# A change to a kernel

A Trainium2 kernel in raw Bass. Each change is traced through the code before it is run; then its result is given, and at the end why.

## The inputs

From the reference program:

~~~python
D_MODEL = 1024
BATCH = 1
SEQ = 512
DEPTH = 2
DEC_BATCH = 8
DEC_SEQ = 16
PAST_LEN = 512
CHUNK = 64
N_EVEN = (DEPTH + 1) // 2
N_ODD = DEPTH // 2
HEAD_DIM = 64
MIX_WIDTH = D_MODEL
FOX_WIDTH = MIX_WIDTH // 2
FOX_HEADS = FOX_WIDTH // HEAD_DIM
RW_WIDTH = MIX_WIDTH - FOX_WIDTH
RW_HEADS = RW_WIDTH // HEAD_DIM
W_LORA = 64
A_LORA = 64
G_LORA = 128
FOX_COLS = 3 * FOX_WIDTH + FOX_HEADS
RW_OFF_W = 3 * RW_WIDTH
RW_OFF_A = RW_OFF_W + W_LORA
RW_OFF_G = RW_OFF_A + A_LORA
RW_COLS = RW_OFF_G + G_LORA
EVEN_IN = FOX_COLS + RW_COLS
Q_BLOCK = 128
GM_CHUNK = 128
GM_GROUPS = 8
GM_WIDTH = D_MODEL
GM_GDIM = GM_WIDTH // GM_GROUPS
D_FF = 2816
FFN_RES_SCALE = 0.5
RMS_EPS = 1e-6
LN_EPS = 1e-5
GN_EPS = 64e-5
kernel_name = 'fox_rwkv7_gmlp_streaming_step'
~~~

The reference program's inputs, by name, type and shape:

~~~text
x_prompt: float32 [1, 512, 1024]
x_sample: float32 [8, 16, 1024]
cache_fox_k: float32 [1, 8, 512, 8, 64]
cache_fox_v: float32 [1, 8, 512, 8, 64]
cache_fox_logf: float32 [1, 8, 512, 8]
state_rwkv: float32 [1, 8, 8, 64, 64]
state_rwkv_shift: float32 [1, 8, 1, 1792]
norm_g: float32 [2, 6, 1024]
ffn_w_in: float32 [2, 2, 1024, 5632]
ffn_w_out: float32 [2, 2, 2816, 1024]
even_w_in: float32 [1, 1024, 3336]
fox_bf: float32 [1, 8]
rw_mu: float32 [1, 1792]
rw_w0: float32 [1, 512]
rw_w2: float32 [1, 64, 512]
rw_a0: float32 [1, 512]
rw_a2: float32 [1, 64, 512]
rw_g2: float32 [1, 128, 512]
rw_kk: float32 [1, 512]
rw_ka: float32 [1, 512]
rw_rk: float32 [1, 8, 64]
rw_ln_g: float32 [1, 512]
rw_ln_b: float32 [1, 512]
even_w_out: float32 [1, 1024, 1024]
gm_w_in: float32 [1, 1024, 2048]
gm_ln_g: float32 [1, 1024]
gm_ln_b: float32 [1, 1024]
gm_w_s: float32 [1, 8, 128, 128]
gm_b_s: float32 [1, 8, 128]
gm_w_out: float32 [1, 1024, 1024]
~~~

## The kernel

This version passes the check below. Parts that the changes do not touch are left out, as marked.

~~~python
import math
from contextlib import ExitStack
import concourse.bass as bass
from concourse import mybir
F32 = mybir.dt.float32
F32R = mybir.dt.float32r
ALU = mybir.AluOpType
ACT = mybir.ActivationFunctionType
AX = mybir.AxisListType.X
P = 128
D = 1024
KD = D // P
SEQ = 512
NSEQ, NEW = 8, 16
TT = SEQ // P + NSEQ * NEW // P
TOK = TT * P
HALF = TOK // 2
D_FF = 2816
FF_CHUNKS = 2
FF_K = D_FF // P // FF_CHUNKS
OUT_N = D // 512
# ... lines 22 to 24 left out
RMS_EPS = 1e-6
LN_EPS = 1e-5
# ... lines 27 to 33 stand in the diff
ATT = {"tri_ones": 512, "tri_streams": P, "causal": P, "sel8": FOXH, "minus_ones": P,
       "minus_heads": P}
def columns(table):
    at, out = 0, {}
    for name, n in table.items():
        out[name] = slice(at, at + n)
# ... lines 40 to 90 left out
def before(stage, what):
    total = 0
    for name, counts in STAGES.items():
        if name == stage:
            return total
        total += counts[what]
    raise KeyError(stage)
def build(nc, io):
    ctx = ExitStack()
    with ctx:
        def sb(name, shape, dt=F32):
            return ctx.enter_context(nc.sbuf_tensor(name, shape, dt))
        def sem(name):
            return ctx.enter_context(nc.semaphore(name))
        x = sb("x", [P, TT, D])
        y = sb("y", [P, TT, D])
        act_hi = sb("act_hi", [P, KD, TOK], F32R)
        act_lo = sb("act_lo", [P, KD, TOK], F32R)
# ... lines 109 to 111 left out
        row_raw = [sb(f"row_raw{i}", [P, 512]) for i in range(2)]
        row_hi = [sb(f"row_hi{i}", [P, 512], F32R) for i in range(2)]
        row_lo = [sb(f"row_lo{i}", [P, 512], F32R) for i in range(2)]
        norm_buf = sb("norm_buf", [P, 4 * D])
        g_post, g_pre = norm_buf[:, 0:D], norm_buf[:, D:2 * D]
        squares = [norm_buf[:, 2 * D:3 * D], norm_buf[:, 3 * D:4 * D]]
        xn_buf = sb("xn_buf", [P, 2 * D])
        xn = [xn_buf[:, 0:D], xn_buf[:, D:2 * D]]
        stat = sb("stat", [P, 8, TT])
        ident = sb("ident", [P, P])
        ones = sb("ones", [P, P])
        warm = sb("warm", [P, 1])
        eps = sb("eps", [P, 4])
        with ExitStack() as ffn:
            hid_hi = ffn.enter_context(nc.sbuf_tensor("hid_hi", [P, FF_K, TOK], F32R))
# ... lines 127 to 132 stand in the diff
            rw = eb("rw", [P, 14, 1 + TOK])
            last_cols = eb("last_cols", [P, 14, 9])
            logf = eb("logf", [P, TT, FOXH])
            with ExitStack() as fox:
                def fb(name, shape, dt=F32):
                    return fox.enter_context(nc.sbuf_tensor(name, shape, dt))
# ... lines 139 to 154 left out
            with ExitStack() as wkv:
                def wb(name, shape, dt=F32):
                    return wkv.enter_context(nc.sbuf_tensor(name, shape, dt))
# ... lines 158 to 171 left out
        with ExitStack() as odd:
            def ob(name, shape):
                return odd.enter_context(nc.sbuf_tensor(name, shape, F32))
# ... lines 175 to 220 left out
        ps = ctx.enter_context(nc.psum_tensor("ps", [P, 8, 512], F32))
        s_x = [sem(f"x{t}_loaded") for t in range(TT)]
        s_const = sem("constants_set")
# ... lines 224 to 231 left out
        s_row_hi = sem("row_hi_written")
        s_row_lo = sem("row_lo_written")
# ... lines 234 to 252 stand in the diff
        s_c, s_ch, s_qrow0 = sem("c_summed"), sem("c_by_head"), sem("q_rows_cleared")
        s_qp, s_vp, s_mx, s_rs = (sem(n) for n in ("q_pair_set", "v_pair_set", "row_max", "row_sum_inverse"))
# ... lines 255 to 284 left out
        def sp_row(sp, i, base, half_base, src):
            sp.wait_ge(s_row_lo, base + i + 1)
            sp.dma_start(row_raw[i % 2][:, :], src).then_inc(s_row_raw[i % 2], 16)
        def act_split_pair(act, c, n):
            act.wait_ge(s_pair_raw[c], (n + 1) * 16)
            act.wait_ge(s_pair_mm[c], n + 1)
            act.activation(pair_hi[c][:, :, :], pair_raw[c][:, :, :], ACT.Copy).then_inc(s_pair_hi[c], 1)
        def dve_split_pair(dve, c, n):
# ... lines 293 to 305 stand in the diff
                pe.wait_ge(s_pair_lo[c], n + 2)
                pe.wait_ge(s_pair_read[c], n + 1)
                for k in range(KD):
                    for w, a in ((pair_hi, act_hi), (pair_hi, act_lo), (pair_lo, act_hi)):
                        for h in range(2):
                            mm = pe.matmul(ps[:, 2 * c + h, 0:HALF], w[c][:, k, :],
                                           a[:, k, h * HALF:(h + 1) * HALF],
# ... lines 313 to 324 stand in the diff
                            mm = pe.matmul(ps[:, 2 * c + h, 0:HALF], w[c][:, k, :],
                                           a[:, k, h * HALF:(h + 1) * HALF],
                                           start=(k == 0 and w is pair_hi and a is act_hi),
# ... lines 328 to 342 stand in the diff
                        if k == 0 and g % 2 == 0 and t == 0:
# ... lines 344 to 371 stand in the diff
                    before(stage, 1) // 2 + c * (OUT_N * FF_K // 2), before(stage, 2) + c * OUT_N)
        LOAD_AHEAD, SPLIT_AHEAD = 8, 4
        def first_pair_of(stage, c=0):
            n = before(stage, 0) + c * FF_K
            if stage == "even_in":
                src = lambda half: ew_in[:, :, half * P:(half + 1) * P]
# ... lines 378 to 384 left out
        def sp_ffn(sp, f, load_next):
            w_in = io["ffn_w_in"][f // 2, f % 2].rearrange("(k p) n -> p k n", p=P)
            w_out = io["ffn_w_out"][f // 2, f % 2]
            for c in range(FF_CHUNKS):
                n0, r0, h0, _ = ffn_counts(f"ffn{f}", c)
                with sp.Fori(1, FF_K) as j:
                    sp_pair(sp, n0 + j, lambda half: w_in[:, :, bass.ds((c * FF_K + j) * P + half * D_FF, P)])
                for i in range(OUT_N * FF_K):
                    n, k = i // FF_K, i % FF_K
# ... lines 394 to 417 stand in the diff
                    act.activation(silu[:, :, :], wide(0), ACT.Silu).then_inc(s_pair_read[0], 1)
                    if not last:
                        act_split_pair(act, 0, n0 + j + 1)
                    act.wait_ge(s_pair_read[1], n0 + j + 2)
# ... lines 422 to 429 stand in the diff
                act_split_row(act, 1, r0, h0)
# ... lines 431 to 440 stand in the diff
                    if not last:
                        dve_split_pair(dve, 0, n0 + j + 1)
                    dve.wait_ge(s_pair_mm[1], n0 + j + 2)
                    dve.wait_ge(s_pair_read[0], n0 + j + 2)
                    dve.wait_ge(s_hid_lo, hb + j + 1)
                    dve.tensor_tensor(hid[:, :, :], silu[:, :, :], wide(2), ALU.mult).then_inc(s_pair_read[1], 1)
                    dve.wait_ge(s_hid_hi, hb + j + 1)
                    dve.tensor_tensor(halves(hid_lo, j), hid[:, :, :], halves(hid_hi, j).bitcast(F32),
# ... lines 449 to 456 stand in the diff
                dve_split_row(dve, 1, r0)
                tile(FF_K - 1, True)
# ... lines 459 to 487 stand in the diff
                    act.wait_ge(s_sq[0], n)
                    act.activation(squares[0][:, 512:D], y[:, s, 512:D], ACT.Square,
                                   accum_out=stat[:, 6, s:s + 1]).then_inc(s_sq[0], 1)
                    act.wait_ge(s_sq[0], n + 1)
# ... lines 492 to 532 stand in the diff
                    dve.reciprocal(stat[:, 5, t:t + 1], stat[:, 4, t:t + 1]).then_inc(s_rc[1], 1)
                    dve.wait_ge(s_rc[1], n + 1)
                    dve.wait_ge(s_gpre, 16 * (m + 1))
                    if n >= 2:
# ... lines 537 to 584 stand in the diff
                if m:
                    sp.wait_ge(s_xn, 5 * m)
                sp.dma_start(g_pre[:, :], io["norm_g"][layer, 2 * i:2 * i + 1, :].broadcast_to([P, D]))\
                  .then_inc(s_gpre, 16)
        NQK, NRW = 4, 7
        ew_in = io["even_w_in"][0].rearrange("(k p) n -> p k n", p=P)
        def sp_even_in(sp):
            n0, r0, h0 = before("even_in", 0), before("even_in", 1), before("even_in", 1) // 2
            sp.wait_ge(s_xn, 10)
# ... lines 594 to 596 left out
            with sp.Fori(1, NQK) as j:
                sp_pair(sp, n0 + j, lambda c: ew_in[:, :, bass.ds(j * 256 + c * P, P)])
            with sp.Fori(0, NRW) as j:
                sp_pair(sp, n0 + NQK + j, lambda c: ew_in[:, :, bass.ds(j * 256 + c * P + FOXC, P)])
            for k in range(KD):
# ... lines 602 to 608 stand in the diff
            for h in range(2):
                cols = slice(h * HALF, (h + 1) * HALF)
                for k in range(KD):
                    for w, a in ((f_hi, act_hi), (f_hi, act_lo), (f_lo, act_hi)):
                        mm = pe.matmul(ps[0:FOXH, 6 + h, 0:HALF], w[:, k, :], a[:, k, cols],
                                       start=(k == 0 and w is f_hi and a is act_hi),
# ... lines 615 to 626 left out
        def act_even_in(act):
            n0, r0, h0 = before("even_in", 0), before("even_in", 1), before("even_in", 1) // 2
            act.wait_ge(s_f_raw, 32)
            act.activation(f_hi[:, :, :], f_raw[:, :, :], ACT.Copy).then_inc(s_f_hi, 1)
            def tile(n, dst, last):
                act.wait_ge(s_pair_mm[0], n + 2)
                act.activation(dst, wide(0), ACT.Copy).then_inc(s_pair_read[0], 1)
# ... lines 634 to 745 left out
        def after(n, lag=0):
# ... lines 747 to 914 left out
            def products(i, slot):
                b = 2 * i + slot
                pe.wait_ge(s_ptr2, after(b))
                pe.wait_ge(s_vc[slot], 16 * i + 16)
                pe.wait_ge(s_ol2, after(b, 1))
                for p in range(4):
                    for k in range(5):
                        v = v_cache[slot][:, k, p * P:(p + 1) * P] if k < 4 else vtok[:, 4, p * P:(p + 1) * P]
                        mm = pe.matmul(ps[:, 0, p * 32:p * 32 + 32], v, prob_t2[:, k * P + p * 32:k * P + p * 32 + 32],
                                       start=(k == 0), stop=(k == 4))
                mm.then_inc(s_o2, 1)
# ... lines 926 to 942 left out
        def products(h):
            return ps[64 * h:64 * h + 64, 0, 0:P].rearrange("p (a c) -> p a c", c=32)[:, :, NEW * h:NEW * h + NEW]
# ... lines 945 to 1018 left out
        F4 = lambda a: a.rearrange("p (k c) -> p k c", k=4)
# ... lines 1020 to 1037 left out
        def stepper(eng, signal, steps, kind):
            names = steps["streams" if kind == "streams" else "prompt"]
            at = [0]
            def to(place):
                if kind == "ahead" and place > at[0]:
                    eng.wait_ge(signal, at[0] + 1)
                    eng.sem_inc(signal, place - at[0])
# ... lines 1045 to 1051 left out
        def sp_rwkv(sp):
# ... lines 1053 to 1070 left out
            for h in range(2):
                sp.dma_start(state_raw[64 * h:64 * h + 64, :, 64 * h:64 * h + 64],
# ... lines 1073 to 1080 stand in the diff
                store(sp, io["rs_s"][0].rearrange("s (p h) v k -> h v (s p) k", h=2)[h],
                      state_raw[64 * h:64 * h + 64, :, 64 * h:64 * h + 64])
        def pe_rwkv_setup(pe):
# ... lines 1084 to 1086 left out
            pe.transpose(ps[:, 0, 128:240], shift_rows[:, :], ident[0:112, 0:112]).then_inc(s_par, 1)
        def act_rwkv_setup(act):
            act.wait_ge(s_par, 1)
            act.activation(par[:, :], ps[:, 0, 0:34], ACT.Copy)
            act.activation(shift[:, :], ps[:, 0, 128:240], ACT.Copy).then_inc(s_par, 1)
# ... lines 1092 to 1143 left out
        def dve_decay_ahead(dve, N, step, streams):
            D, A, E, L = N
# ... lines 1146 to 1228 left out
        def dve_rwkv_tile(dve, tile, streams, to_streams):
            D, A, E, L = tile_counts(tile, streams)
# ... lines 1231 to 1382 left out
        def pool_rwkv_tile(pool, tile, streams, to_streams):
            D, A, E, L = tile_counts(tile, streams)
# ... lines 1385 to 1400 left out
        def pe_rwkv_tile(pe, tile, streams, to_streams):
            D, A, E, L = tile_counts(tile, streams)
# ... lines 1403 to 1555 left out
        def rwkv(eng, tile):
# ... lines 1557 to 1559 left out
            tile(eng, 4, True, False)
        def sp_mixer_out(sp, stage, w, load_next, first=0, last=OUT_N * KD):
            r0 = before(stage, 1)
            for i in range(first, last):
                n, k = i // KD, i % KD
# ... lines 1565 to 1577 stand in the diff
            def evict(g, t):
                wait_output(dve, g, t, KD, r0, g0)
                bank = (ODD_BANKS if g % 2 else EVEN_BANKS)[t]
# ... lines 1581 to 1589 stand in the diff
        gm_in = io["gm_w_in"][0]
        def sp_gmlp(sp):
            n0, r0, g0 = (before("gm_in", i) for i in range(3))
            w = gm_in.rearrange("(k p) n -> p k n", p=P)
            sp.wait_ge(s_evict, g0 * TT + 1)
# ... lines 1595 to 1604 left out
            with sp.Fori(1, N_GPAIR) as j:
                sp_pair(sp, n0 + j, lambda c: w[:, :, bass.ds(j * 256 + c * P, P)])
            for i in range(OUT_N * KD):
                n, k = i // KD, i % KD
# ... lines 1609 to 1615 stand in the diff
            for g in range(GROUPS):
                pe.transpose(ps[:, 4 + g // 4, g % 4 * P:(g % 4 + 1) * P], ws[:, g, :], ident[:, :])
                mm = pe.transpose(ps[:, 6 + g // 4, g % 4 * P:(g % 4 + 1) * P], ws_new[:, g, :], ident[:, :])
# ... lines 1619 to 1623 left out
            pe.wait_ge(s_evict, (g0 + OUT_N) * TT + 1)
            for t in range(TT):
# ... lines 1626 to 1629 left out
                for g in range(GROUPS):
                    bank = t % 4 * 2 + g // 4
# ... lines 1632 to 1637 left out
        def act_gmlp(act):
            n0, r0, g0 = (before("gm_in", i) for i in range(3))
# ... lines 1640 to 1653 left out
            def evict(g, t):
                wait_output(act, g, t, KD, r0, g0)
                act.activation(y[:, t, g * 512:(g + 1) * 512], ps[:, (ODD_BANKS if g % 2 else EVEN_BANKS)[t], :],
                               ACT.Gelu, accum_out=ln_stat[:, g, t:t + 1]).then_inc(s_evict, 1)
# ... lines 1658 to 1671 left out
        def dve_gmlp(dve):
# ... lines 1673 to 1696 left out
            for s in range(TT + 2):
                if s < TT:
                    v = y[:, s, :]
                    dve.scalar_tensor_tensor(out=v, in0=v, scalar=ln_stat[:, 2, s:s + 1], in1=ln_g[:, :],
                                             op0=ALU.add, op1=ALU.mult).then_inc(s_vgain, 1)
                    dve.wait_ge(s_vgain, s + 1)
                    dve.scalar_tensor_tensor(out=v, in0=v, scalar=ln_stat[:, 5, s:s + 1], in1=ln_b[:, :],
                                             op0=ALU.mult, op1=ALU.add).then_inc(s_v, 1)
# ... lines 1705 to 1712 left out
                if 0 <= s - 2 < TT:
                    t = s - 2
                    dve.wait_ge(s_ghi, t + 1)
                    cols = slice(t * P, (t + 1) * P)
                    dve.tensor_tensor(act_lo[:, :, cols], gated[t % 2], act_hi[:, :, cols].bitcast(F32),
                                      ALU.subtract).then_inc(s_glo, 1)
            dve.wait_ge(s_glo, TT)
            dve.wait_ge(s_new_v, 16)
        def store(sp, dst, src):
            sp.dma_start(dst, src).then_inc(s_store, 16)
            stores.append(16)
        stores = []
        @block.sync
        def _(sp):
            sp_norm_gains(sp, 0)
            for t in range(TT - 1):
# ... lines 1729 to 1755 stand in the diff
                    store(sp, io["y_prompt"][0, t * P:(t + 1) * P, :], x[:, t, :])
                else:
                    store(sp, io["y_sample"].rearrange("s t d -> (s t) d"), x[:, t, :])
            sp.wait_ge(s_store, sum(stores))
        @block.gpsimd
        def _(pool):
            pool.memset(ident[:, :], 0.0).then_inc(s_const, 1)
            pool.memset(eps[:, 0:1], RMS_EPS).then_inc(s_const, 1)
# ... lines 1764 to 1766 left out
            pool.memset(eps[:, 1:2], 0.0).then_inc(s_const, 1)
            pool.wait_ge(s_const, 3)
            pool.affine_select(out=ident[:, :], in_=ident[:, :], compare_op=ALU.not_equal, fill=1.0,
                               base=0, pattern=[[-1, P]], channel_multiplier=1).then_inc(s_const, 1)
# ... lines 1771 to 1777 stand in the diff
            pool_rwkv_first(pool)
            rwkv(pool, pool_rwkv_tile)
            for m in (2, 3, 4):
                pool_norm(pool, m)
            pool.memset(ws_new[:, :, :], 0.0).then_inc(s_ws0, 1)
            pool_norm(pool, 5)
            pool_norm(pool, 6)
        @block.scalar
        def _(act):
            act.sem_inc(s_pair_read[0], 1)
# ... lines 1788 to 1796 stand in the diff
            act_streams(act)
# ... lines 1798 to 1813 stand in the diff
            dve.sem_inc(s_rwd, 1)
            dve.sem_inc(s_pair_lo[0], 1)
            dve.sem_inc(s_pair_lo[1], 1)
            dve.sem_inc(s_pair_read[1], 1)
            dve.sem_inc(s_hid_lo, 1)
            dve.sem_inc(s_row_lo, 2)
            dve.sem_inc(s_evict, 1)
            for s in (s_nm, s_ol, s_ktd, s_nm2, s_ol2):
# ... lines 1822 to 1829 stand in the diff
            dve_prompt(dve)
            dve_streams(dve)
            dve_rwkv_setup(dve)
# ... lines 1833 to 1860 stand in the diff
            pe_prompt_c(pe)
# ... lines 1862 to 1864 left out
            pe_rwkv_first(pe)
# ... lines 1866 to 1882 stand in the diff
        "fl_s": (1, NSEQ, NEW, FOXH), "rs_s": (1, NSEQ, FOXH, HEAD, HEAD), "rsh_s": (1, NSEQ, 1, 14 * P),
# ... lines 1884 to 1914 left out
def kernel(**inputs):
# ... lines 1916 to 1923 left out
    arrays, io = {}, {}
    for name, a in given.items():
        arrays[f"in_{name}_dram"] = a
        io[name] = nc.dram_tensor(f"in_{name}_dram", a.shape, _mybir.dt.from_np(a.dtype), kind="ExternalInput").ap()
    for i, (name, shape) in enumerate(OUTS.items()):
        io[name] = nc.dram_tensor(f"out_{i}_dram", shape, _mybir.dt.float32, kind="ExternalOutput").ap()
# ... lines 1930 to 1932 left out
~~~

## The check

Each version is built for the chip and then run in the instruction-level simulator with its race detector on. The run must end, and the outputs must be finite and agree with the reference within bounds. A version can fail by a data race, a semaphore race, a deadlock, NaN or inf, wrong values, a read of memory that it has not written, or a refusal by the build. The simulator fills memory that was never written with NaN and refuses most reads of bytes that still belong to an earlier tile.

## Change 1, to the kernel above

~~~diff
--- before.py
+++ after.py
@@ -27,7 +27,8 @@
 GN_EPS = 64e-5
 EVEN_BANKS = (4, 5, 6, 7, 0)
 ODD_BANKS = (1, 2, 3, 4, 5)
-NORM_BANKS = (6, 4)
+TURN_BANKS = (6, 0, 6, 4, 6)
+RING = TAIL = 7
 FFN = (FF_CHUNKS * FF_K, FF_CHUNKS * OUT_N * FF_K, FF_CHUNKS * OUT_N)
 STAGES = {"ffn0": FFN, "even_in": (11, KD, 1), "even_out": (0, OUT_N * KD, OUT_N), "ffn1": FFN, "ffn2": FFN,
           "gm_in": (KD // 2, OUT_N * KD, OUT_N), "gm_out": (0, OUT_N * KD, OUT_N), "ffn3": FFN, "end": (0, 0, 0)}
@@ -127,6 +128,9 @@
             hid_lo = ffn.enter_context(nc.sbuf_tensor("hid_lo", [P, FF_K, TOK], F32R))
             silu = ffn.enter_context(nc.sbuf_tensor("silu", [P, 2, HALF], F32))
             hid = ffn.enter_context(nc.sbuf_tensor("hid", [P, 2, HALF], F32))
+            for i in range(2, RING):
+                row_hi.append(ffn.enter_context(nc.sbuf_tensor(f"row_hi{i}", [P, 512], F32R)))
+                row_lo.append(ffn.enter_context(nc.sbuf_tensor(f"row_lo{i}", [P, 512], F32R)))
         with ExitStack() as even:
             def eb(name, shape, dt=F32):
                 return even.enter_context(nc.sbuf_tensor(name, shape, dt))
@@ -234,19 +238,19 @@
         s_row_mm = sem("row_products")
         s_out = sem("outputs_summed")
         s_evict = sem("outputs_read")
-        s_y0 = sem("y_cleared")
         s_gpost = sem("g_post_loaded")
         s_gpre = sem("g_pre_loaded")
         s_sq = [sem("post_squares"), sem("pre_squares")]
         s_rt = [sem("post_root"), sem("pre_root")]
         s_rc = [sem("post_reciprocal"), sem("pre_reciprocal")]
-        s_yg, s_bias = sem("y_times_gain"), sem("root_bias")
+        s_yg = [sem("y_times_gain_low"), sem("y_times_gain_high")]
+        s_bias = sem("root_bias")
         s_xnew = sem("x_updated")
         s_xn = sem("xn_written")
         s_tr = sem("xn_transposed")
         s_ahi = sem("act_hi_written")
         s_alo = sem("act_lo_written")
-        s_store = sem("y_stored")
+        s_store, s_rsp = sem("y_stored"), sem("prompt_state_stored")
         s_f_raw, s_f_hi, s_f_split, s_f_mm = (sem(n) for n in ("f_raw_loaded", "f_hi_written", "f_split", "f_products"))
         s_att_const, s_z, s_fa, s_logf = (sem(n) for n in ("att_const_loaded", "f_logits", "f_functions", "logf_done"))
         s_rw0, s_last, s_kt, s_kt_read = (sem(n) for n in ("rw_zeroed", "last_cols_copied", "k_turned", "k_read"))
@@ -293,13 +297,18 @@
             dve.wait_ge(s_pair_hi[c], n + 1)
             dve.tensor_tensor(pair_lo[c][:, :, :], pair_raw[c][:, :, :], pair_hi[c][:, :, :].bitcast(F32),
                               ALU.subtract).then_inc(s_pair_lo[c], 1)
+        def ring(base):
+            return 2 if base == before("even_in", 1) else RING
         def act_split_row(act, i, base, half_base):
+            n = ring(base)
             act.wait_ge(s_row_raw[i % 2], (half_base + i // 2 + 1) * 16)
-            act.wait_ge(s_row_mm, base + i + 1)
-            act.activation(row_hi[i % 2][:, :], row_raw[i % 2][:, :], ACT.Copy).then_inc(s_row_hi, 1)
+            if base + i >= n:
+                act.wait_ge(s_row_mm, base + max(0, i - n + 1))
+            act.activation(row_hi[i % n][:, :], row_raw[i % 2][:, :], ACT.Copy).then_inc(s_row_hi, 1)
         def dve_split_row(dve, i, base):
+            n = ring(base)
             dve.wait_ge(s_row_hi, base + i + 1)
-            dve.tensor_tensor(row_lo[i % 2][:, :], row_raw[i % 2][:, :], row_hi[i % 2][:, :].bitcast(F32),
+            dve.tensor_tensor(row_lo[i % n][:, :], row_raw[i % 2][:, :], row_hi[i % n][:, :].bitcast(F32),
                               ALU.subtract).then_inc(s_row_lo, 1)
         def pe_pair(pe, n):
             for c in range(2):
@@ -313,12 +322,13 @@
                                            start=(k == 0 and w is pair_hi and a is act_hi),
                                            stop=(k == KD - 1 and w is pair_lo))
                 mm.then_inc(s_pair_mm[c], 1)
-        def pe_first_pair(pe, n, normed):
+        def pe_first_pair(pe, n, m=None):
             for c in range(2):
                 pe.wait_ge(s_pair_lo[c], n + 2)
                 pe.wait_ge(s_pair_read[c], n + 1)
             for h in range(2):
-                pe.wait_ge(s_alo, normed - 2 * (1 - h))
+                if m is not None:
+                    pe.wait_ge(s_alo, 5 * m + (5 if h else 3))
                 for c in range(2):
                     for k in range(KD):
                         for w, a in ((pair_hi, act_hi), (pair_hi, act_lo), (pair_lo, act_hi)):
@@ -328,15 +338,27 @@
                                            stop=(k == KD - 1 and w is pair_lo))
                     if h:
                         mm.then_inc(s_pair_mm[c], 1)
+                    elif m:
+                        pe_turn(pe, m, 3 + c)
         def split_ahead(eng, split, n):
             for c in range(2):
                 split(eng, c, n)
-        def pe_rows(pe, kt, groups, base, group_base, left_hi, left_lo, left_ready):
+        def pe_rows(pe, kt, groups, base, group_base, left_hi, left_lo, left_ready, m=None):
+            def products(g, k, t):
+                i, bank = g * kt + k, (ODD_BANKS if g % 2 else EVEN_BANKS)[t]
+                n = ring(base)
+                for w, a in ((row_hi, left_hi), (row_hi, left_lo), (row_lo, left_hi)):
+                    mm = pe.matmul(ps[:, bank, :], a[:, k, t * P:(t + 1) * P], w[i % n][:, :],
+                                   start=(k == 0 and w is row_hi and a is left_hi),
+                                   stop=(k == kt - 1 and w is row_lo))
+                if t == TT - 1:
+                    mm.then_inc(s_row_mm, 1)
+                elif k == kt - 1:
+                    mm.then_inc(s_out, 1)
             for g in range(groups):
-                banks = ODD_BANKS if g % 2 else EVEN_BANKS
-                for k in range(kt):
-                    i = g * kt + k
-                    pe.wait_ge(s_row_lo, base + i + 3)
+                by_row = kt - TAIL if m is not None and g == groups - 1 else kt
+                for k in range(by_row):
+                    pe.wait_ge(s_row_lo, base + g * kt + k + 3)
                     if g == 0:
                         left_ready(k)
                     for t in range(TT):
@@ -344,28 +366,30 @@
                             pe.wait_ge(s_evict, (group_base + g) * TT + 1)
                         if k == 0 and g % 2 == 1 and t == 3:
                             pe.wait_ge(s_evict, (group_base + g - 1) * TT + 3)
-                        for w, a in ((row_hi, left_hi), (row_hi, left_lo), (row_lo, left_hi)):
-                            mm = pe.matmul(ps[:, banks[t], :], a[:, k, t * P:(t + 1) * P],
-                                           w[i % 2][:, :],
-                                           start=(k == 0 and w is row_hi and a is left_hi),
-                                           stop=(k == kt - 1 and w is row_lo))
-                        if t == TT - 1:
-                            mm.then_inc(s_row_mm, 1)
-                        elif k == kt - 1:
-                            mm.then_inc(s_out, 1)
+                        products(g, k, t)
+                if by_row < kt:
+                    for t in range(TT):
+                        for k in range(by_row, kt):
+                            if t == 0:
+                                pe.wait_ge(s_row_lo, base + g * kt + k + 3)
+                            if t >= 2 and k == by_row + 4 and m < NORMS:
+                                if t == 2:
+                                    pe.wait_ge(s_evict, (group_base + g) * TT + 1)
+                                pe_turn(pe, m, t - 2)
+                            products(g, k, t)
         def wait_output(eng, g, t, kt, base, group_base):
             if t < TT - 1:
                 eng.wait_ge(s_out, (group_base + g) * (TT - 1) + t + 1)
             else:
-                eng.wait_ge(s_row_mm, base + (g + 1) * kt + 2)
-        def splits_and_outputs(kt, groups, split, evict):
+                eng.wait_ge(s_row_mm, base + (g + 1) * kt)
+        def splits_and_outputs(kt, groups, split, evict, last=True):
             done = 0
             for g in range(groups):
                 until = min((g + 1) * kt + 2, groups * kt)
                 for i in range(done, until):
                     split(i)
                 done = until
-                for t in range(TT):
+                for t in range(TT if last or g < groups - 1 else 0):
                     evict(g, t)
         def ffn_counts(stage, c):
             return (before(stage, 0) + c * FF_K, before(stage, 1) + c * (OUT_N * FF_K),
@@ -394,24 +418,24 @@
                     if i == OUT_N * FF_K - LOAD_AHEAD:
                         (first_pair_of(f"ffn{f}", c + 1) if c + 1 < FF_CHUNKS else load_next)(sp)
                     sp_row(sp, i, r0, h0, w_out[(c * FF_K + k) * P:(c * FF_K + k + 1) * P, n * 512:(n + 1) * 512])
-        def pe_ffn(pe, f, normed):
-            with pe.Fori(0, FF_CHUNKS) as c:
+        def pe_ffn(pe, f, m, m_next):
+            for c in range(FF_CHUNKS):
                 n0, r0, _, g0 = ffn_counts(f"ffn{f}", c)
-                pe.wait_ge(s_evict, g0 * TT + 1)
-                pe_first_pair(pe, n0, normed)
+                if c:
+                    pe.wait_ge(s_evict, g0 * TT - 1)
+                pe_first_pair(pe, n0, None if c else m)
                 with pe.Fori(1, FF_K) as j:
                     pe_pair(pe, n0 + j)
                 for h in range(2):
                     pe.wait_ge(s_pair_read[h], n0 + FF_K + 1)
                 def hidden_ready(k):
                     pe.wait_ge(s_hid_lo, hid_base(f, c) + k + 2)
-                pe_rows(pe, FF_K, OUT_N, r0, g0, hid_hi, hid_lo, hidden_ready)
+                pe_rows(pe, FF_K, OUT_N, r0, g0, hid_hi, hid_lo, hidden_ready, m_next if c else None)
         def hid_base(f, c):
             return (f * FF_CHUNKS + c) * FF_K
-        def act_ffn(act, f):
-            with act.Fori(0, FF_CHUNKS) as c:
-                n0, r0, h0, _ = ffn_counts(f"ffn{f}", c)
-                hb = hid_base(f, c)
+        def act_ffn(act, f, m):
+            for c in range(FF_CHUNKS):
+                n0, r0, h0, g0 = ffn_counts(f"ffn{f}", c)
                 def tile(j, last):
                     act.wait_ge(s_pair_mm[0], n0 + j + 2)
                     act.wait_ge(s_pair_read[1], n0 + j + 1)
@@ -422,8 +446,6 @@
                     act.activation(halves(hid_hi, j), hid[:, :, :], ACT.Copy).then_inc(s_hid_hi, 1)
                     if not last:
                         act_split_pair(act, 1, n0 + j + 1)
-                if f == 3:
-                    split_ahead(act, act_split_pair, n0)
                 with act.Fori(0, FF_K - 1) as j:
                     tile(j, False)
                 act_split_row(act, 0, r0, h0)
@@ -431,10 +453,12 @@
                 tile(FF_K - 1, True)
                 for i in range(2, OUT_N * FF_K):
                     act_split_row(act, i, r0, h0)
-                    if i == OUT_N * FF_K - SPLIT_AHEAD and f < 3:
+                    if c == 1 and i == FF_K + 3:
+                        act_norm_halves(act, m, g0 + OUT_N)
+                    if i == OUT_N * FF_K - SPLIT_AHEAD and (f < 3 or c == 0):
                         split_ahead(act, act_split_pair, n0 + FF_K)
         def dve_ffn(dve, f):
-            with dve.Fori(0, FF_CHUNKS) as c:
+            for c in range(FF_CHUNKS):
                 n0, r0, h0, g0 = ffn_counts(f"ffn{f}", c)
                 hb = hid_base(f, c)
                 def tile(j, last):
@@ -449,8 +473,6 @@
                                       ALU.subtract).then_inc(s_hid_lo, 1)
                     if not last:
                         dve_split_pair(dve, 1, n0 + j + 1)
-                if f == 3:
-                    split_ahead(dve, dve_split_pair, n0)
                 with dve.Fori(0, FF_K - 1) as j:
                     tile(j, False)
                 dve_split_row(dve, 0, r0)
@@ -459,29 +481,42 @@
                 def split(i):
                     if i > 1:
                         dve_split_row(dve, i, r0)
-                    if i == OUT_N * FF_K - SPLIT_AHEAD and f < 3:
+                    if i == OUT_N * FF_K - SPLIT_AHEAD and (f < 3 or c == 0):
                         split_ahead(dve, dve_split_pair, n0 + FF_K)
                 def evict(g, t):
                     wait_output(dve, g, t, FF_K, r0, g0)
                     bank = (ODD_BANKS if g % 2 else EVEN_BANKS)[t]
-                    dve.wait_ge(s_evict, g0 * TT + 1)
-                    dve.wait_ge(s_y0, f + 1)
                     dst = y[:, t, g * 512:(g + 1) * 512]
-                    dve.tensor_tensor(dst, dst, ps[:, bank, :], ALU.add).then_inc(s_evict, 1)
-                splits_and_outputs(FF_K, OUT_N, split, evict)
+                    if c == 0:
+                        dve.tensor_copy(dst, ps[:, bank, :]).then_inc(s_evict, 1)
+                    else:
+                        dve.wait_ge(s_evict, g0 * TT + 1)
+                        dve.tensor_tensor(dst, dst, ps[:, bank, :], ALU.add).then_inc(s_evict, 1)
+                splits_and_outputs(FF_K, OUT_N, split, evict, last=(c == 0))
+            return lambda t: evict(OUT_N - 1, t)
         NORMS = 6
-        def act_norm(act, m, scale, groups):
-            if m == 0:
-                act.wait_ge(s_const, 4)
+        def act_norm_halves(act, m, groups):
             act.activation(warm[:, :], eps[:, 0:1], ACT.Sqrt)
             first = 10 * (m - 1)
-            for t in range(TT if m else 0):
+            for t in range(TT):
                 act.wait_ge(s_evict, (groups - 2) * TT + t + 2)
                 if first + t:
                     act.wait_ge(s_sq[0], first + t)
                 act.activation(squares[0][:, 0:512], y[:, t, 0:512], ACT.Square,
                                accum_out=stat[:, 0, t:t + 1]).then_inc(s_sq[0], 1)
+        def act_norm(act, m, scale=1, groups=0):
+            if m == 0:
+                act.wait_ge(s_const, 4)
+                act.activation(warm[:, :], eps[:, 0:1], ACT.Sqrt)
+            first = 10 * (m - 1)
             for s in range(TT + 2):
+                if 0 <= s - 2 < TT and m < NORMS:
+                    t = s - 2
+                    act.wait_ge(s_tr, 5 * m + t + 1)
+                    b = TURN_BANKS[t]
+                    act.activation(act_hi[:, :, t * P:(t + 1) * P],
+                                   ps[:, b:b + 2, :].rearrange("p a (k c) -> p (a k) c", c=P),
+                                   ACT.Copy).then_inc(s_ahi, 1)
                 if m and s < TT:
                     n = first + TT + s
                     act.wait_ge(s_evict, groups * TT - TT + s + 2)
@@ -492,41 +527,36 @@
                     act.wait_ge(s_bias, m)
                     act.activation(stat[:, 1, s:s + 1], stat[:, 6, s:s + 1], ACT.Sqrt, bias=stat[:, 7, s:s + 1],
                                    scale=1 / D / scale ** 2).then_inc(s_rt[0], 1)
-                if 0 <= s - 1 < TT and m < NORMS:
-                    t = s - 1
+                if s < TT and m < NORMS:
+                    n = 5 * m + s
                     if m:
-                        act.wait_ge(s_xnew, 5 * (m - 1) + t + 1)
+                        act.wait_ge(s_xnew, 5 * (m - 1) + s + 1)
                     else:
-                        act.wait_ge(s_x[t], 16)
-                    n = 5 * m + t
+                        act.wait_ge(s_x[s], 16)
                     if n:
                         act.wait_ge(s_sq[1], n)
-                    act.activation(squares[1][:, :], x[:, t, :], ACT.Square,
-                                   accum_out=stat[:, 3, t:t + 1]).then_inc(s_sq[1], 1)
+                    act.activation(squares[1][:, :], x[:, s, :], ACT.Square,
+                                   accum_out=stat[:, 3, s:s + 1]).then_inc(s_sq[1], 1)
                     act.wait_ge(s_sq[1], n + 1)
-                    act.activation(stat[:, 4, t:t + 1], stat[:, 3, t:t + 1], ACT.Sqrt, bias=eps[:, 0:1],
+                    act.activation(stat[:, 4, s:s + 1], stat[:, 3, s:s + 1], ACT.Sqrt, bias=eps[:, 0:1],
                                    scale=1 / D).then_inc(s_rt[1], 1)
-                if 0 <= s - 2 < TT and m < NORMS:
-                    t = s - 2
-                    act.wait_ge(s_tr, 5 * m + t + 1)
-                    b = NORM_BANKS[t % 2]
-                    act.activation(act_hi[:, :, t * P:(t + 1) * P],
-                                   ps[:, b:b + 2, :].rearrange("p a (k c) -> p (a k) c", c=P),
-                                   ACT.Copy).then_inc(s_ahi, 1)
-        def dve_norm(dve, m, scale=1):
+        def dve_norm(dve, m, scale=1, evict=None):
             if m:
                 dve.wait_ge(s_sq[0], 10 * (m - 1) + TT)
                 dve.tensor_scalar(stat[:, 7, :], stat[:, 0, :], 1 / D / scale ** 2, RMS_EPS / scale ** 2,
                                   ALU.mult, ALU.add).then_inc(s_bias, 1)
+                dve.wait_ge(s_gpost, 16 * m)
             for s in range(TT + 2):
+                if 0 <= s - 2 < TT and m < NORMS:
+                    t = s - 2
+                    dve.wait_ge(s_ahi, 5 * m + t + 1)
+                    b = TURN_BANKS[t]
+                    cols = slice(t * P, (t + 1) * P)
+                    dve.tensor_tensor(act_lo[:, :, cols],
+                                      ps[:, b:b + 2, :].rearrange("p a (k c) -> p (a k) c", c=P),
+                                      act_hi[:, :, cols].bitcast(F32), ALU.subtract).then_inc(s_alo, 1)
                 if m and s < TT:
-                    n = 5 * (m - 1) + s
-                    dve.wait_ge(s_rt[0], n + 1)
-                    dve.reciprocal(stat[:, 2, s:s + 1], stat[:, 1, s:s + 1]).then_inc(s_rc[0], 1)
-                    dve.wait_ge(s_rc[0], n + 1)
-                    dve.wait_ge(s_yg, 10 * (m - 1) + 2 * (s + 1))
-                    dve.scalar_tensor_tensor(out=x[:, s, :], in0=y[:, s, :], scalar=stat[:, 2, s:s + 1],
-                                             in1=x[:, s, :], op0=ALU.mult, op1=ALU.add).then_inc(s_xnew, 1)
+                    evict(s)
                 if 0 <= s - 1 < TT and m < NORMS:
                     t, n = s - 1, 5 * m + s - 1
                     dve.wait_ge(s_rt[1], n + 1)
@@ -537,48 +567,40 @@
                         dve.wait_ge(s_tr, n - 1)
                     dve.scalar_tensor_tensor(out=xn[t % 2][:, :], in0=x[:, t, :], scalar=stat[:, 5, t:t + 1],
                                              in1=g_pre[:, :], op0=ALU.mult, op1=ALU.mult).then_inc(s_xn, 1)
-                if 0 <= s - 2 < TT and m < NORMS:
-                    t = s - 2
-                    dve.wait_ge(s_ahi, 5 * m + t + 1)
-                    b = NORM_BANKS[t % 2]
-                    cols = slice(t * P, (t + 1) * P)
-                    dve.tensor_tensor(act_lo[:, :, cols],
-                                      ps[:, b:b + 2, :].rearrange("p a (k c) -> p (a k) c", c=P),
-                                      act_hi[:, :, cols].bitcast(F32), ALU.subtract).then_inc(s_alo, 1)
-        CLEARING = (0, 2, 3, 5)
+                if m and s < TT:
+                    n = 5 * (m - 1) + s
+                    dve.wait_ge(s_sq[0], 10 * (m - 1) + TT + s + 1)
+                    dve.tensor_tensor(y[:, s, 512:D], y[:, s, 512:D], g_post[:, 512:D], ALU.mult)\
+                       .then_inc(s_yg[1], 1)
+                    dve.wait_ge(s_rt[0], n + 1)
+                    dve.reciprocal(stat[:, 2, s:s + 1], stat[:, 1, s:s + 1]).then_inc(s_rc[0], 1)
+                    dve.wait_ge(s_rc[0], n + 1)
+                    dve.wait_ge(s_yg[0], n + 1)
+                    dve.wait_ge(s_yg[1], n + 1)
+                    dve.scalar_tensor_tensor(out=x[:, s, :], in0=y[:, s, :], scalar=stat[:, 2, s:s + 1],
+                                             in1=x[:, s, :], op0=ALU.mult, op1=ALU.add).then_inc(s_xnew, 1)
         def pool_norm(pool, m):
-            for t in range(TT if m else 0):
-                for half in range(2):
-                    n = 10 * (m - 1) + TT * half + t
-                    pool.wait_ge(s_sq[0], n + 1)
-                    pool.wait_ge(s_gpost, 16 * m)
-                    part = slice(512 * half, 512 * half + 512)
-                    pool.tensor_tensor(y[:, t, part], y[:, t, part], g_post[:, part], ALU.mult).then_inc(s_yg, 1)
-            if m in CLEARING:
-                if m:
-                    pool.wait_ge(s_xnew, 5 * m)
-                pool.memset(y[:, :, :], 0.0).then_inc(s_y0, 1)
-        def pe_norm(pe, m, groups):
-            if m == 0:
-                pe.wait_ge(s_const, 4)
-            else:
-                pe.wait_ge(s_evict, groups * TT + 1)
+            pool.wait_ge(s_gpost, 16 * m)
             for t in range(TT):
-                n = 5 * m + t
-                pe.wait_ge(s_xn, n + 1)
-                if n >= 2:
-                    pe.wait_ge(s_alo, n - 1)
-                b = NORM_BANKS[t % 2]
-                for k in range(KD):
-                    mm = pe.transpose(ps[:, b + k // 4, k % 4 * P:(k % 4 + 1) * P],
-                                      xn[t % 2][:, k * P:(k + 1) * P], ident[:, :])
-                mm.then_inc(s_tr, 1)
+                pool.wait_ge(s_sq[0], 10 * (m - 1) + t + 1)
+                pool.tensor_tensor(y[:, t, 0:512], y[:, t, 0:512], g_post[:, 0:512], ALU.mult).then_inc(s_yg[0], 1)
+        def pe_turn(pe, m, t):
+            n = 5 * m + t
+            pe.wait_ge(s_xn, n + 1)
+            if t >= 2:
+                pe.wait_ge(s_alo, n - 1)
+            b = TURN_BANKS[t]
+            for k in range(KD):
+                mm = pe.transpose(ps[:, b + k // 4, k % 4 * P:(k % 4 + 1) * P],
+                                  xn[t % 2][:, k * P:(k + 1) * P], ident[:, :])
+            mm.then_inc(s_tr, 1)
         def sp_norm_gains(sp, m):
             layer, i = divmod(m, 3)
             if m:
                 pl, pi = divmod(m - 1, 3)
                 if m > 1:
-                    sp.wait_ge(s_yg, 10 * (m - 1))
+                    sp.wait_ge(s_yg[0], 5 * (m - 1))
+                    sp.wait_ge(s_yg[1], 5 * (m - 1))
                 sp.dma_start(g_post[:, :], io["norm_g"][pl, 2 * pi + 1:2 * pi + 2, :].broadcast_to([P, D]))\
                   .then_inc(s_gpost, 16)
             if m < NORMS:
@@ -602,7 +624,7 @@
                 sp_row(sp, k, r0, h0, io["even_w_in"][0, k * P:(k + 1) * P, 2 * FOXW:3 * FOXW])
         def pe_even_in(pe):
             n0, r0, g0 = (before("even_in", i) for i in range(3))
-            pe_first_pair(pe, n0, 2 * TT)
+            pe_first_pair(pe, n0, 1)
             with pe.Fori(1, NQK + NRW) as j:
                 pe_pair(pe, n0 + j)
             pe.wait_ge(s_f_split, 1)
@@ -1073,8 +1095,8 @@
                              io["state_rwkv"][0].rearrange("s (p h) v k -> h v (s p) k", h=2)[h]).then_inc(s_st, 16)
             sp.wait_ge(s_rwa, at[1]("prompt_state"))
             for h in range(2):
-                store(sp, io["rs_p"][0, 0].rearrange("(p h) v k -> h v p k", h=2)[h],
-                      F4(prompt_state[64 * h:64 * h + 64, :])[:, :, 64 * h:64 * h + 64])
+                sp.dma_start(io["rs_p"][0, 0].rearrange("(p h) v k -> h v p k", h=2)[h],
+                             F4(prompt_state[64 * h:64 * h + 64, :])[:, :, 64 * h:64 * h + 64]).then_inc(s_rsp, 16)
             sp.wait_ge(s_rwa, at[1]("out7"))
             sp.wait_ge(s_rwd, at[0]("s7"))
             for h in range(2):
@@ -1565,13 +1587,15 @@
                 if i == OUT_N * KD - LOAD_AHEAD:
                     load_next(sp)
                 sp_row(sp, i, r0, r0 // 2, w[k * P:(k + 1) * P, n * 512:(n + 1) * 512])
-        def pe_mixer_out(pe, stage):
-            pe_rows(pe, KD, OUT_N, before(stage, 1), before(stage, 2), act_hi, act_lo, lambda k: None)
-        def act_mixer_out(act, stage):
+        def pe_mixer_out(pe, stage, m):
+            pe_rows(pe, KD, OUT_N, before(stage, 1), before(stage, 2), act_hi, act_lo, lambda k: None, m)
+        def act_mixer_out(act, stage, m):
             r0 = before(stage, 1)
             for i in range(OUT_N * KD):
                 act_split_row(act, i, r0, r0 // 2)
-                if i == OUT_N * KD - SPLIT_AHEAD and stage == "even_out":
+                if i == KD + 3:
+                    act_norm_halves(act, m, before(stage, 2) + OUT_N)
+                if i == OUT_N * KD - SPLIT_AHEAD:
                     split_ahead(act, act_split_pair, before(stage, 0))
         def dve_mixer_out(dve, stage):
             r0, g0 = before(stage, 1), before(stage, 2)
@@ -1581,9 +1605,10 @@
                 dve.tensor_copy(y[:, t, g * 512:(g + 1) * 512], ps[:, bank, :]).then_inc(s_evict, 1)
             def split(i):
                 dve_split_row(dve, i, r0)
-                if i == OUT_N * KD - SPLIT_AHEAD and stage == "even_out":
+                if i == OUT_N * KD - SPLIT_AHEAD:
                     split_ahead(dve, dve_split_pair, before(stage, 0))
-            splits_and_outputs(KD, OUT_N, split, evict)
+            splits_and_outputs(KD, OUT_N, split, evict, last=False)
+            return lambda t: evict(OUT_N - 1, t)
         N_GPAIR = STAGES["gm_in"][0]
         GROUPS = D // P
         spatial_loads = 4 + 2 * NSEQ
@@ -1609,7 +1634,7 @@
                 sp_row(sp, i, r0, r0 // 2, gm_in[k * P:(k + 1) * P, D + n * 512:D + (n + 1) * 512])
         def pe_gmlp(pe):
             n0, r0, g0 = (before("gm_in", i) for i in range(3))
-            pe_first_pair(pe, n0, 5 * TT)
+            pe_first_pair(pe, n0, 4)
             with pe.Fori(1, N_GPAIR) as j:
                 pe_pair(pe, n0 + j)
             pe.wait_ge(s_gm, 16 * spatial_loads)
@@ -1729,27 +1754,28 @@
                 sp.dma_start(x[:, t, :], io["x_prompt"][0, t * P:(t + 1) * P, :]).then_inc(s_x[t], 16)
             sp.dma_start(x[:, 4, :], io["x_sample"].rearrange("s t d -> (s t) d")).then_inc(s_x[TT - 1], 16)
             first_pair_of("ffn0")(sp)
+            sp_norm_gains(sp, 1)
             sp_ffn(sp, 0, first_pair_of("even_in"))
-            sp_norm_gains(sp, 1)
             sp_even_in(sp)
             sp_even_outputs(sp)
             sp_streams(sp)
             sp_mixer_out(sp, "even_out", io["even_w_out"][0], None, 0, 2)
             sp_rwkv(sp)
+            sp_norm_gains(sp, 2)
             sp_mixer_out(sp, "even_out", io["even_w_out"][0], first_pair_of("ffn1"), 2)
-            sp_norm_gains(sp, 2)
+            sp.wait_ge(s_rsp, 32)
             sp.wait_ge(s_store, sum(stores))
+            sp_norm_gains(sp, 3)
             sp_ffn(sp, 1, first_pair_of("ffn2"))
-            sp_norm_gains(sp, 3)
+            sp_norm_gains(sp, 4)
             sp_ffn(sp, 2, first_pair_of("gm_in"))
-            sp_norm_gains(sp, 4)
+            sp_norm_gains(sp, 5)
             sp_gmlp(sp)
             sp.wait_ge(s_v, TT)
             sp.dma_start(io["gv_s"][0].rearrange("s t d -> (s t) d"), y[:, TT - 1, :]).then_inc(s_new_v, 16)
             sp_mixer_out(sp, "gm_out", io["gm_w_out"][0], first_pair_of("ffn3"))
-            sp_norm_gains(sp, 5)
+            sp_norm_gains(sp, 6)
             sp_ffn(sp, 3, lambda sp: None)
-            sp_norm_gains(sp, 6)
             for t in range(TT):
                 sp.wait_ge(s_xnew, 5 * (NORMS - 1) + t + 1)
                 if t < TT - 1:
@@ -1771,7 +1797,6 @@
             pool.sem_inc(s_rwp, 1)
             pool.sem_inc(s_pm, 2)
             pool.sem_inc(s_pm2, 2)
-            pool_norm(pool, 0)
             pool_norm(pool, 1)
             pool_prompt(pool)
             pool_streams(pool)
@@ -1788,9 +1813,9 @@
             act.sem_inc(s_rwa, 1)
             for s in (s_ex, s_ptr, s_oh, s_kta, s_cs, s_q2, s_ex2, s_ptr2, s_oh2):
                 act.sem_inc(s, 2)
-            act_norm(act, 0, 1, 0)
+            act_norm(act, 0)
             split_ahead(act, act_split_pair, 0)
-            act_ffn(act, 0)
+            act_ffn(act, 0, 1)
             act_norm(act, 1, 0.5, 4)
             act_even_in(act)
             act_prompt(act)
@@ -1798,16 +1823,17 @@
             act_rwkv_setup(act)
             act_rwkv_first(act)
             rwkv(act, act_rwkv_tile)
-            act_mixer_out(act, "even_out")
+            act.wait_ge(s_rsp, 32)
+            act_mixer_out(act, "even_out", 2)
             act_norm(act, 2, 1, before("ffn1", 2))
-            act_ffn(act, 1)
+            act_ffn(act, 1, 3)
             act_norm(act, 3, 0.5, before("ffn2", 2))
-            act_ffn(act, 2)
+            act_ffn(act, 2, 4)
             act_norm(act, 4, 0.5, before("gm_in", 2))
             act_gmlp(act)
-            act_mixer_out(act, "gm_out")
+            act_mixer_out(act, "gm_out", 5)
             act_norm(act, 5, 1, before("ffn3", 2))
-            act_ffn(act, 3)
+            act_ffn(act, 3, 6)
             act_norm(act, 6, 0.5, before("end", 2))
         @block.vector
         def _(dve):
@@ -1822,8 +1848,7 @@
                 dve.sem_inc(s, 2)
             dve_norm(dve, 0)
             split_ahead(dve, dve_split_pair, 0)
-            dve_ffn(dve, 0)
-            dve_norm(dve, 1, 0.5)
+            dve_norm(dve, 1, 0.5, dve_ffn(dve, 0))
             dve_even_in(dve)
             dve_even_outputs(dve)
             dve_prompt_c(dve)
@@ -1833,28 +1858,23 @@
             dve_rwkv_first(dve)
             rwkv(dve, dve_rwkv_tile)
             dve.wait_ge(s_rwd, tile_counts(0, True)[0]("s7"))
-            dve_mixer_out(dve, "even_out")
-            dve_norm(dve, 2)
-            dve_ffn(dve, 1)
-            dve_norm(dve, 3, 0.5)
-            dve_ffn(dve, 2)
-            dve_norm(dve, 4, 0.5)
+            dve_norm(dve, 2, 1, dve_mixer_out(dve, "even_out"))
+            dve_norm(dve, 3, 0.5, dve_ffn(dve, 1))
+            dve_norm(dve, 4, 0.5, dve_ffn(dve, 2))
             dve_gmlp(dve)
-            dve_mixer_out(dve, "gm_out")
-            dve_norm(dve, 5)
-            dve_ffn(dve, 3)
-            dve_norm(dve, 6, 0.5)
+            dve_norm(dve, 5, 1, dve_mixer_out(dve, "gm_out"))
+            dve_norm(dve, 6, 0.5, dve_ffn(dve, 3))
         @block.tensor
         def _(pe):
             pe.sem_inc(s_rwe, 1)
             pe.sem_inc(s_pair_mm[0], 1)
             pe.sem_inc(s_pair_mm[1], 1)
-            pe.sem_inc(s_row_mm, 2)
             for s in (s_sc, s_pt, s_o, s_tk, s_c2, s_sc2, s_pt2, s_o2):
                 pe.sem_inc(s, 2)
-            pe_norm(pe, 0, 0)
-            pe_ffn(pe, 0, 1 * TT)
-            pe_norm(pe, 1, 4)
+            pe.wait_ge(s_const, 4)
+            for t in range(TT):
+                pe_turn(pe, 0, t)
+            pe_ffn(pe, 0, 0, 1)
             pe_even_in(pe)
             pe.wait_ge(s_last, 2)
             pe_even_outputs(pe)
@@ -1866,17 +1886,13 @@
             rwkv(pe, pe_rwkv_tile)
             pe.wait_ge(s_rwa, tile_counts(0, True)[1]("out7"))
             pe.wait_ge(s_rwd, tile_counts(0, True)[0]("s7"))
-            pe_mixer_out(pe, "even_out")
-            pe_norm(pe, 2, before("ffn1", 2))
-            pe_ffn(pe, 1, 3 * TT)
-            pe_norm(pe, 3, before("ffn2", 2))
-            pe_ffn(pe, 2, 4 * TT)
-            pe_norm(pe, 4, before("gm_in", 2))
+            pe_mixer_out(pe, "even_out", 2)
+            pe_ffn(pe, 1, 2, 3)
+            pe_ffn(pe, 2, 3, 4)
             pe_gmlp(pe)
             pe.wait_ge(s_glo, TT)
-            pe_mixer_out(pe, "gm_out")
-            pe_norm(pe, 5, before("ffn3", 2))
-            pe_ffn(pe, 3, 6 * TT)
+            pe_mixer_out(pe, "gm_out", 5)
+            pe_ffn(pe, 3, 5, 6)
 OUTS = {"y_prompt": (1, SEQ, D), "y_sample": (NSEQ, NEW, D), "fk_p": (1, 1, SEQ, FOXH, HEAD),
         "fv_p": (1, 1, SEQ, FOXH, HEAD), "fl_p": (1, 1, SEQ, FOXH), "rs_p": (1, 1, FOXH, HEAD, HEAD),
         "rsh_p": (1, 1, 1, 14 * P), "fk_s": (1, NSEQ, NEW, FOXH, HEAD), "fv_s": (1, NSEQ, NEW, FOXH, HEAD),
~~~

### Trace

1. Hunks in order.
- `NORM_BANKS` becomes `TURN_BANKS = (6, 0, 6, 4, 6)`; `RING = TAIL = 7`.
- `row_hi2..6`, `row_lo2..6` are allocated inside the `ffn` scope: 20 KiB per partition.
- Semaphores: `s_y0` goes, `s_yg` becomes two, `s_rsp` is new.
- Row splits use slot `i % n`; n = 2 for even_in, 7 elsewhere; new `s_row_mm` wait.
- `pe_first_pair` waits on `s_alo` by m and issues turns 3, 4.
- `pe_rows`: the last group's final 7 rows run tile-major, with turns 0..2 inside.
- `wait_output` loses `+ 2`; PE's pre-increment of `s_row_mm` goes.
- FFN chunk loops unrolled; chunk 0 copies into `y`; last-group evictions move into `dve_norm`.
- `act_norm_halves` is split off; the norm loops are reordered; DVE gains the high half, Pool the low.
- `pe_norm` becomes `pe_turn`.
- Mixers take m; first-pair splits also run in gm_out.
- SP: `sp_norm_gains` move earlier; `rs_p` stores signal `s_rsp`.

2. Ring slots, base 0, kt = 11, by_row = 4. Rows 15..21 occupy slots 1..6, 0: seven distinct. ACT's split of row 21 waits `s_row_mm` ≥ 15 (row 14, row-major, done before the tail). The next stage's row 0 waits ≥ base, all earlier rows. `s_row_mm` still increments once per row at t = 4, so `base + (g+1)*kt` = 22 marks tile 4. Mixer, kt = 8: tail rows 9..15, split 15 waits base + 9, row 8. The counts agree.

3. Bank wait in the mixer tail. `k == 0 and g % 2 == 1 and t == 3` still runs, since by_row = 1 keeps k = 0 row-major. Banks 4, 5 are evicted first.

4. Turn banks, m = 1, group_base 2, g = 1. Turn 0 writes 6, 7 after `s_evict` ≥ 16; with the pre-increment of 1 that is all of group 2, freeing 6, 7, 0. Turn 1 writes 0, 1; bank 1 is tile 0's output, evicted by DVE at s = 0, before `xn` of tile 1 (s = 2) that the turn waits for. Turn 2 waits `s_alo` ≥ 6, tile 0's read. Turn 3 writes 4, 5: `xn` 3 is written at s = 4 after `evict(4)`, which waits for its own read to finish? It does not wait directly, but `xn` 3 follows on DVE's FIFO queue after `evict(3)`, `evict(4)`, a reciprocal and waits. The Trainium skill's page "PSUM — Partial Sum Buffer" gives VectorE a strict FIFO; the order of read completion against a later instruction's increment is the residual risk.

5. First pair after the norm. `pe_ffn` no longer waits on `s_evict` for c = 0. h = 0 writes banks 0 and 2 after `s_alo` ≥ 5m + 3: tile 1's turn in 0, 1 is read, and `act_lo` of tile 2 comes at s = 4, after `evict(1)` of bank 2. HALF = 320 columns lie within tiles 0..2. h = 1 writes 1, 3 after 5m + 5. For c = 1, g0 = 2: `s_evict` ≥ 9 is 8 evictions, group 0 plus banks 1, 2, 3. Banks 0..3 are free. Later `s_evict` ≥ 11 guards bank 4.

6. Mixer tail reads `act_hi`, `act_lo` as the left operand while the norm rewrites them. Turn 0 at t = 2 lets ACT write columns 0..127; PE is reading tile 2, and tiles 0, 1 finished earlier on PE, whose matmuls complete in program order. Turn 2 at t = 4 rewrites tile 2. Disjoint throughout.

7. Deadlock in the tail, m = 1. PE turn 0 needs `xn` 0: DVE s = 0 needs `s_sq[0]` ≥ 5 (halves, placed at i = 14, needing `s_evict` up to 16; DVE evicts group 2 after split 12, which ACT has issued). Turn 1, before tile 3 ends, needs `xn` 1 at DVE s = 2: `act_lo` 0, `evict(2)` (tile 2 done), `s_rt[1]` ≥ 7 from ACT s = 1. Met. Turn 2 needs DVE s = 3: `s_ahi` tile 1 from ACT s = 3's head, after ACT s = 2, which needs `s_xnew` tile 2, DVE s = 2's end. Met; `evict(3)` is ready. Turn 3 needs `evict(4)` and ACT s = 3. Turn 4 waits `s_alo` tile 2. No cycle.

8. SP order. `sp_norm_gains(sp, 3)` waits `s_yg` ≥ 10 and `s_xn` ≥ 15, norm 2 complete; this needs only even_out rows and turns up to 2 (`xn` 4 waits `s_tr` ≥ 13). But `xn` 4 at DVE s = 5 follows `act_lo` 3, needing turn 3, inside `pe_first_pair`, which needs ffn1's first pair, loaded through `load_next` earlier and split at i = 12. Available. `sp_norm_gains(sp, 1)` waits `s_xn` ≥ 5 of norm 0, all turns upfront. `sp_norm_gains(sp, 5)` precedes `sp_gmlp`; gm_in's first pair came in `sp_ffn(2)`. `sp_norm_gains(sp, 2)` waits `s_xn` ≥ 10, long met.

9. `hb` in `act_ffn` is removed. The printed ACT tile lines use `n0` only, and the hunks' context covers the tile: no use of `hb` remains.

10. Clearing of `y` removed. Chunk 0's copy into `y` follows the previous norm's `x` update on the same DVE queue, and between the two DVE waits for `s_rt[1]`, which ACT raises behind its `s_xnew` wait. Pool's low-half write is ordered by `s_yg[0]` before that update. `squares[0]` halves are chained by `s_sq[0]`: m = 2 starts at ≥ 10. DVE's high-half gain waits `s_sq[0]` ≥ 6 + s, ACT's read. `stat[:, 7]` rewrite follows `s_rt[0]` waits of the prior norm.

11. Aliasing. `row_hi2..6` belong to the `ffn` scope but are used in even_out and gm_out, whose scopes may reuse those addresses. In even_out ACT waits `s_rsp` ≥ 32, which suggests `prompt_state` overlaps. Do others overlap? The streams' `state_raw` stores signal only `s_store`, which ACT and DVE never wait on. In gm_out, odd buffers such as the `gated` source may overlap; ACT's rows follow `act_gmlp`, DVE's follow `s_glo`. The hid buffers take 2 × 28160 + 2 × 2560 = 61440 bytes, so the rings sit at offsets 61440..81920 of the scope; `rw` alone is 35896. The fox, wkv and odd allocation lists are left out, so the overlap cannot be fixed.

12. gm_out first-pair split for ffn3 now sits at i = 12. SP loads that pair at i = 8, before `sp_row` 8; ACT's split 8 needs it only afterward. No cycle. Whether `pair_hi` aliases gmlp data is in left-out lines. The total space cannot be formed; the ffn scope at 80 KiB competes with an even scope that is likely as large.

13. Weighing. No printed line yields a certain failure. The riskiest new access is the write of `row_hi2..6` over freed even-scope bytes, closed for `prompt_state` by `act.wait_ge(s_rsp, 32)`; other overlaps remain possible races. The forecast is a pass.

Verdict before the run: it passes the check (chance of passing: 62 in 100).

### Result

The version failed with a data race.

~~~text
RaceCondition: Single-core race (core 0)
WRITE(ws_new) without proper synchronization with prior op READ(hid_lo) which is PE instruction #11917, but this WRITE is only synchronized with PE instructions through #11912.
Prior Instruction I-11669 :  PE Matmult out=[dt.float32@ps_set+1024:[[4096, 128], [1, 512]]] in=[dt.float32r@row_hi4_set:[[512, 128], [1, 512]], dt.float32r@hid_lo_set+128:[[7040, 128], [1, 128]]] start_tensor_calc=False stop_tensor_calc=False tile_size=(128, 128) tile_position=(0, 0) 
Current Instruction I-1211 :  PL Memset out=[dt.float32@ws_new_set:[[1024, 128], [1, 1024]]] mode=Const constant=0  update:S[ws_new_cleared]++1
~~~

## Trying a fix

The Pool memset of `ws_new` lands on bytes that PE matmul #11917 still reads as `hid_lo`; Pool is ordered only through PE #11912. Offset 1024 of `ps` is bank 2, `hid_lo` column 128 is tile 1, and `row_hi4` is slot 4, row 18: the tile-major tail of ffn2's second group. The memset follows `pool_norm(pool, 4)`. That used to wait for both halves' squares, up to `s_sq[0]` ≥ 40; the high squares follow all evictions. The rewritten loop stops at `10 * (m - 1) + t + 1`, at most 35, which proves only the first group's evictions. Pool needs an end-of-norm wait for the high squares. Put inside `pool_norm`, it also stands before `pool_prompt`, which follows norm 1 and likely reuses the same scope.

~~~diff
--- before.py
+++ after.py
@@ -585,4 +585,5 @@
                 pool.wait_ge(s_sq[0], 10 * (m - 1) + t + 1)
                 pool.tensor_tensor(y[:, t, 0:512], y[:, t, 0:512], g_post[:, 0:512], ALU.mult).then_inc(s_yg[0], 1)
+            pool.wait_ge(s_sq[0], 10 * m)
         def pe_turn(pe, m, t):
             n = 5 * m + t
~~~

For m = 4 the wait is 40: ACT's high square of tile 4, after `s_evict` for `evict(4)`, after `s_row_mm` of PE's last product. Every read of `hid_lo` is then ordered before the memset. All low gains are issued before the wait, so DVE is not starved and no cycle forms; later increments of `s_sq[0]` follow on ACT behind its own waits. What remains is a hidden fault in gm_out or ffn3, whose ring buffers reuse odd bytes; row 2's load follows DVE's first split there. Chance of passing: 80 in 100.

The patched version passed the check.

The run confirms the cure in the simulator; the patched version was not run on a chip. For norms 2, 3, 5 and 6 the wait adds nothing that Pool's next wait or the end does not bring. After norm 1 too it gives up no overlap: `pool_prompt` begins with a wait for `s_kt_read`, which DVE raises only after its own norm 1. "row 18: the tile-major tail" is false: `hid_lo` offset 128 is k = 0, row 11, still row-major. The forecast's "ring buffers reuse odd bytes" is a guess that rests on left-out allocation lines, and the run showed no hidden fault in gm_out or ffn3.

## Why change 1 failed

The rule comes from the Trainium skill's page "Trainium Architecture — The Big Picture": engines are ordered only by semaphores, and unsynchronised access to shared memory is a real hazard. In the passing kernel the high-half gain loop protected the memset, which has no wait of its own.

A chip is exposed too: zeros landing before the read would remove low-order terms. In the simulated run the read came first, so the damage depends on timing (not run).

The trace in hindsight. Step 10 took the `pool_norm` rewrite as "Clearing of `y` removed" and checked only `y`, `squares[0]` and `stat`. It never listed the waits lost with Pool's high-half loop. No step visited the printed line after `for m in (2, 3, 4): pool_norm(pool, m)`, the memset of `ws_new`.

Step 11 raised scope aliasing in one direction only, "`row_hi2..6` belong to the `ffn` scope". It did not ask who first writes a gMLP buffer while ffn2 still runs. The allocation of `ws_new` is left out, but the closed `ffn` scope and the shortened wait were printed and marked this write as a risk that step 13 passed over.

The patched version leaves unchanged the code behind the concerns of step 4 (turn 3 against `evict(4)`) and step 11 (`state_raw` stores); the simulator did not object.

To carry over. When a change shortens or removes an engine's waits, read the next instructions on that queue and recompute what each is now ordered behind, above all those that have no wait of their own. Check especially a first write to a buffer that reuses the bytes of a closed scope whose readers may still be running.
